# A change to a kernel

A Trainium2 kernel in Tile. Each change is traced through the code before it is run; then its result is given, and at the end why.

## The inputs

From the reference program:

~~~python
D_MODEL = 1024
BATCH = 1
SEQ = 256
DEPTH = 2
HEAD_DIM = 64
NA_HEADS = 8
NA_WIDTH = NA_HEADS * HEAD_DIM
GRID_W = 64
NA_KH_MAX = 8
NA_KW = 16
NA_QCOLS = 16
NA_KCOLS = NA_QCOLS + NA_KW
SW_HEADS = 8
SW_KV_HEADS = 2
SW_GROUP = SW_HEADS // SW_KV_HEADS
SW_WIDTH = SW_HEADS * HEAD_DIM
SW_KV_WIDTH = SW_KV_HEADS * HEAD_DIM
SW_WINDOW = 128
SW_BLOCK = 128
ROT_DIM = HEAD_DIM // 4
ROPE_THETA = 500000.0
OFF_QNA = NA_WIDTH
OFF_KNA = 2 * NA_WIDTH
OFF_VNA = 3 * NA_WIDTH
OFF_QSW = OFF_VNA + SW_WIDTH
OFF_KSW = OFF_QSW + SW_KV_WIDTH
OFF_VSW = OFF_KSW + SW_KV_WIDTH
N_BRANCHES = 2
PROJ_COLS = OFF_VSW + N_BRANCHES * D_MODEL
D_FF_DENSE = 2816
N_EXPERTS = 8
TOP_K = 2
D_FF_EXPERT = 3584
N_DENSE_LAYERS = (DEPTH + 1) // 2
N_MOE_LAYERS = DEPTH // 2
DEEPNORM_ALPHA = (2 * DEPTH) ** 0.25
DEEPNORM_BETA = (8 * DEPTH) ** -0.25
LN_EPS = 1e-5
NEG_INF = -1e30
kernel_name = "hybrid_natten_swa_moe_deepnorm"
~~~

The reference program's inputs, by name, type and shape:

~~~text
x: float32 [1, 256, 1024]
emb_ln_g: float32 [1024]
emb_ln_b: float32 [1024]
w_in: float32 [2, 1024, 4352]
b_gate: float32 [2, 2048]
na_rpb: float32 [2, 8, 15, 31]
sw_sink: float32 [2, 8]
w_branch_na: float32 [2, 512, 1024]
w_branch_sw: float32 [2, 512, 1024]
w_out: float32 [2, 1024, 1024]
ln1_g: float32 [2, 1024]
ln1_b: float32 [2, 1024]
ffn_w_gate: float32 [1, 1024, 2816]
ffn_w_up: float32 [1, 1024, 2816]
ffn_w_down: float32 [1, 2816, 1024]
moe_router: float32 [1, 1024, 8]
moe_w_gate: float32 [1, 8, 1024, 3584]
moe_w_up: float32 [1, 8, 1024, 3584]
moe_w_down: float32 [1, 8, 3584, 1024]
ln2_g: float32 [2, 1024]
ln2_b: float32 [2, 1024]
~~~

## The kernel

This version passes the check below.

~~~python
import math
from contextlib import ExitStack
import numpy as np
import concourse.bass as bass
import concourse.tile as tile
from concourse import mybir
from concourse.bass import ds
from concourse._compat import with_exitstack
F32 = mybir.dt.float32
F32R = mybir.dt.float32r
I32 = mybir.dt.int32
AF = mybir.ActivationFunctionType
OP = mybir.AluOpType
AX = mybir.AxisListType
S, D, DEPTH = 256, 1024, 2
KC = D // 128
HD = 64
NH = 8
GRID_W, NA_KW = 64, 16
PROJ = 4352
FD, FE, NE = 2816, 3584, 8
ALPHA = (2 * DEPTH) ** 0.25
EPS = 1e-5
NEG = -1e30
RPB_R, RPB_C = 15, 31
SLOTS = 128
C_COS, C_SIN, C_SWM, C_NAM, C_TRI, C_IOTA, C_ID, C_J, C_LOW, C_END = np.cumsum(
    [0, 16, 16, 512, 64, 128, 128, 128, 128, 64]).tolist()
def make_consts():
    c = np.zeros((128, C_END), np.float32)
    inv = np.float32(1.0) / (np.float32(500000.0) ** (np.arange(0, 16, 2, dtype=np.float32) / np.float32(16)))
    ang = np.arange(S, dtype=np.float32)[:, None] * inv[None, :].astype(np.float32)
    c[:, C_COS:C_SIN] = np.cos(ang).reshape(2, 128, 8).transpose(1, 0, 2).reshape(128, 16)
    c[:, C_SIN:C_SWM] = np.sin(ang).reshape(2, 128, 8).transpose(1, 0, 2).reshape(128, 16)
    q = np.arange(S)[:, None]
    k = np.arange(S)[None, :]
    m = np.where(np.abs(q - k) <= 128, 0.0, NEG).astype(np.float32)
    c[:, C_SWM:C_NAM] = m.reshape(2, 128, S).transpose(1, 0, 2).reshape(128, 512)
    qc = GRID_W - 1 - np.arange(128)[:, None] % GRID_W
    kc = np.arange(GRID_W)[None, :]
    st = np.clip(qc - NA_KW // 2, 0, GRID_W - NA_KW)
    c[:, C_NAM:C_TRI] = np.where((kc >= st) & (kc < st + NA_KW), 0.0, NEG)
    p = np.arange(128)
    c[:, C_TRI:C_IOTA] = (p[:, None] < p[None, :])
    c[:, C_IOTA:C_ID] = p[None, :] + 1
    c[:, C_ID:C_J] = np.eye(128)
    c[p, C_J + p + 63 - 2 * (p % 64)] = 1.0
    c[:, C_LOW:C_END] = (np.arange(8)[None, :] < np.arange(8)[:, None]).reshape(1, 64)
    return c
@with_exitstack
def tile_encoder(ctx: ExitStack, tc: tile.TileContext, x_in, emb_g, emb_b, w_in, b_gate, na_rpb, sw_sink,
                 w_bna, w_bsw, w_out, ln1_g, ln1_b, ffn_g, ffn_u, ffn_d, router, moe_g, moe_u, moe_d,
                 ln2_g, ln2_b, pcol_in, consts_in, out):
    nc = tc.nc
    pe, act, dve, pool = nc.tensor, nc.scalar, nc.vector, nc.gpsimd
    cp = ctx.enter_context(tc.tile_pool(name="consts", bufs=1))
    wp = ctx.enter_context(tc.tile_pool(name="weights", bufs=4))
    xp = ctx.enter_context(tc.tile_pool(name="xres", bufs=1))
    sp = ctx.enter_context(tc.tile_pool(name="small", bufs=4))
    pp = ctx.enter_context(tc.tile_pool(name="psum", bufs=4, space=bass.MemoryType.PSUM))
    def mm_bank():
        return pp.tile([128, 512], F32, tag="mm", name="mm")
    def acc_bank(i):
        return pp.tile([128, 512], F32, tag=f"a{i}", name=f"a{i}", bufs=1)
    flip = [0]
    def tr_bank():
        flip[0] ^= 1
        return acc_bank(2 + flip[0])
    def y_bank():
        flip[0] ^= 1
        return acc_bank(flip[0])
    xt = xp.tile([128, 2, D], F32, name="x")
    xsrc = x_in[0].rearrange("(t p) d -> p t d", p=128)
    nc.sync.dma_start(xt[:, 0], xsrc[:, 0])
    act.dma_start(xt[:, 1], xsrc[:, 1])
    cst = cp.tile([128, C_END], F32, name="cst")
    nc.sync.dma_start(cst, consts_in)
    pcol = cp.tile([128, 96], F32, name="pcol")
    act.dma_start(pcol, pcol_in)
    ident = cst[:, C_ID:C_J]
    rev = cst[:, C_J:C_LOW]
    tri = cst[:, C_TRI:C_IOTA]
    iota = cst[:, C_IOTA:C_ID]
    low = cst[:, C_LOW:C_END].rearrange("p (e f) -> p e f", e=NE)
    cos = cst[:, C_COS:C_SIN].rearrange("p (t f) -> p t f", t=2)
    sin = cst[:, C_SIN:C_SWM].rearrange("p (t f) -> p t f", t=2)
    swm = cst[:, C_SWM:C_NAM].rearrange("p (t k) -> p t k", t=2)
    nam = cst[:, C_NAM:C_TRI]
    sinks = cp.tile([128, DEPTH, NH], F32, name="sinks")
    pool.dma_start(sinks, sw_sink.rearrange("l h -> (l h)").partition_broadcast(128))
    revr = cp.tile([128, 128], F32R, name="revr")
    dve.tensor_copy(revr, rev)
    eps = cp.tile([128, 1], F32, name="eps")
    dve.memset(eps, EPS)
    hold = []
    def hold_back(n, a, v):
        hold[:] = [n, a.ins, v.ins]
    def load_w(src, a, b):
        raw = wp.tile([128, 2048], F32, tag="raw", name="raw")[:, :a * b].rearrange("p (a b) -> p a b", a=a)
        nc.sync.dma_start(raw, src)
        hi = wp.tile([128, 2048], F32R, tag="hi", name="hi")[:, :a * b].rearrange("p (a b) -> p a b", a=a)
        lo = wp.tile([128, 2048], F32R, tag="lo", name="lo")[:, :a * b].rearrange("p (a b) -> p a b", a=a)
        behind, after = hold and hold[0] <= 0, hold[1:]
        if hold:
            hold[0] -= 1
            if hold[0] < -8:
                hold.clear()
        with ExitStack() as es:
            if behind:
                es.enter_context(tc.issue_after(after[0]))
            act.activation(hi, raw, AF.Copy)
        with ExitStack() as es:
            if behind:
                es.enter_context(tc.issue_after(after[1]))
            dve.tensor_sub(lo, raw, hi)
        return hi, lo
    def mm3(o, lh, ll, rh, rl, first, last):
        pe.matmul(o, lh, rh, start=first, stop=False)
        pe.matmul(o, lh, rl, start=False, stop=False)
        pe.matmul(o, ll, rh, start=False, stop=last)
    def ln_stats(v):
        st = sp.tile([128, 2, 6], F32, name="bnst")
        mv = sp.tile([128, 2], F32, name="bnmv")
        rs = sp.tile([128, 1], F32, name="bnrs")
        for i in range(2):
            dve.bn_stats(st[:, i], v[:, i * 512:(i + 1) * 512])
        dve.bn_aggr(mv, st)
        act.activation(rs, mv[:, 1:2], AF.Sqrt, bias=eps)
        dve.reciprocal(rs, rs)
        return mv[:, 0:1], rs
    def ln_norm(v):
        mean, rs = ln_stats(v)
        dve.tensor_scalar(v, v, mean, rs, op0=OP.subtract, op1=OP.mult)
    def bcast(v):
        g = xp.tile([128, D], F32, tag="gb", name="gb", bufs=1)
        pool.dma_start(g, v.partition_broadcast(128))
        return g
    def ln_apply(x, gsrc, bsrc, eng):
        g = bcast(gsrc)
        for t in range(2):
            eng.tensor_mul(x[:, t], x[:, t], g)
        b = bcast(bsrc)
        for t in range(2):
            eng.tensor_add(x[:, t], x[:, t], b)
    def ln_col(ln, c):
        return pcol[:, ln * 16 + c:ln * 16 + c + 1], pcol[:, ln * 16 + 8 + c:ln * 16 + 9 + c]
    def to_xT(x, ln, full=None):
        if full is None:
            hi = xp.tile([128, KC, S], F32R, tag="xTh", name="xTh")
            lo = xp.tile([128, KC, S], F32R, tag="xTl", name="xTl")
        for c2 in range(KC // 2):
            ps = mm_bank().rearrange("p (c s) -> p c s", c=2)
            for t in range(2):
                for i in range(2):
                    c = 2 * c2 + i
                    pe.transpose(ps[:, i, t * 128:(t + 1) * 128], x[:, t, c * 128:(c + 1) * 128], ident)
            if full is not None:
                f = full[:, 2 * c2:2 * c2 + 2]
            else:
                f = sp.tile([128, 2, S], F32, tag="xTf", name="xTf", bufs=2)
            for i in range(2):
                c = 2 * c2 + i
                g, b = ln_col(ln, c)
                if full is not None and i:
                    dve.tensor_scalar(f[:, i], ps[:, i], g, b, op0=OP.mult, op1=OP.add)
                else:
                    a = act.activation(f[:, i], ps[:, i], AF.Identity, bias=b, scale=g)
            if full is None:
                dve.tensor_copy(hi[:, 2 * c2:2 * c2 + 2], f)
                v = dve.tensor_sub(lo[:, 2 * c2:2 * c2 + 2], f, hi[:, 2 * c2:2 * c2 + 2])
        if full is None:
            hold_back(2, a, v)
            return hi, lo
    def residual(x, accs):
        for t in range(2):
            for n in range(2):
                sl = x[:, t, n * 512:(n + 1) * 512]
                dve.scalar_tensor_tensor(sl, sl, ALPHA, accs[2 * t + n], op0=OP.mult, op1=OP.add)
            ln_norm(x[:, t])
    def mixer(l, xh, xl, x, mp):
        win = w_in[l].rearrange("(c p) n -> p c n", p=128)
        def proj_x(c0, n, evict):
            pss = [mm_bank() for _ in range(2)]
            for kh in range(2):
                wh, wl = load_w(win[:, kh * 4:kh * 4 + 4, c0:c0 + n], 4, n)
                for t in range(2):
                    for k in range(4):
                        c = kh * 4 + k
                        tk = slice(t * 128, (t + 1) * 128)
                        mm3(pss[t][:, :n], xh[:, c, tk], xl[:, c, tk], wh[:, k], wl[:, k], c == 0, c == 7)
            for t in range(2):
                evict(t, pss[t][:, :n])
        def proj_w(c0, evict):
            wh, wl = load_w(win[:, :, c0:c0 + 256], 8, 256)
            ps = mm_bank().rearrange("p (m s) -> p m s", m=2)
            for m in range(2):
                for c in range(KC):
                    cs = slice(m * 128, (m + 1) * 128)
                    mm3(ps[:, m], wh[:, c, cs], wl[:, c, cs], xh[:, c], xl[:, c], c == 0, c == 7)
            evict(ps)
        qksw = mp.tile([128, 2, 10, HD], F32, tag="qksw", name="qksw")
        vsw = mp.tile([128, 2, 2, HD], F32, name="vsw")
        vna = mp.tile([128, 2, NH, HD], F32, name="vna")
        qkT = mp.tile([128, 2, 4, S], F32, tag="qkT", name="qkT")
        qsT = mp.tile([128, 4, S], F32, name="qsT")
        ksT = mp.tile([128, 2, S], F32, name="ksT")
        gl = mp.tile([128, 16, S], F32, name="gl")
        def ev_kv(t, ps):
            act.activation(qksw[:, t, 8:10].rearrange("p h d -> p (h d)"), ps[:, :128], AF.Copy)
            act.activation(vsw[:, t].rearrange("p h d -> p (h d)"), ps[:, 128:256], AF.Copy)
        def ev_q(t, ps):
            act.activation(qksw[:, t, 0:8].rearrange("p h d -> p (h d)"), ps, AF.Copy, scale=0.125)
        proj_x(2048, 256, ev_kv)
        proj_x(1536, 512, ev_q)
        x1, x2 = qksw[:, :, :, 0:8], qksw[:, :, :, 8:16]
        cb = cos[:, :, None, :].to_broadcast([128, 2, 10, 8])
        sb = sin[:, :, None, :].to_broadcast([128, 2, 10, 8])
        rope = mp.tile([128, 3, 2, 10, 8], F32, tag="pt", name="rope", bufs=2)
        ra, rb, rc = (rope[:, i] for i in range(3))
        dve.tensor_mul(ra, x1, cb)
        dve.tensor_mul(rb, x2, sb)
        dve.tensor_mul(rc, x1, sb)
        dve.tensor_sub(x1, ra, rb)
        dve.tensor_mul(ra, x2, cb)
        dve.tensor_add(x2, ra, rc)
        kdup = mp.tile([128, 2, 2, 2, HD], F32, tag="pt", name="kdup", bufs=2)
        for i in range(2):
            dve.tensor_copy(kdup[:, :, :, i], qksw[:, :, 8:10])
        for c2 in range(3):
            ps = tr_bank().rearrange("p (c s) -> p c s", c=2)
            for i in range(2):
                for t in range(2):
                    ts = slice(t * 128, (t + 1) * 128)
                    src = qksw[:, t, 4 * c2 + 2 * i:4 * c2 + 2 * i + 2] if c2 < 2 else kdup[:, t, i]
                    pe.transpose(ps[:, i, ts], src.rearrange("p h d -> p (h d)"), ident)
            act.activation(qsT[:, 2 * c2:2 * c2 + 2] if c2 < 2 else ksT, ps, AF.Copy)
        def attend(c, qT, kT, v, sc, add, sink):
            nm = sp.tile([128, 4], F32, name="nm")
            src = []
            if add is None:
                nbh = mp.tile([128, 2, 2, S], F32R, tag="qksw", name="nbh")
            for i in range(2):
                pr = slice(i * 64, (i + 1) * 64)
                ps = mm_bank().rearrange("p (t s) -> p t s", t=2)
                if add is None:
                    nbl = sp.tile([128, 2, S], F32R, tag="xTf", name="nbl", bufs=2)
                    act.activation(nbh[:, i], sc[:, i], AF.Copy)
                    dve.tensor_sub(nbl, sc[:, i], nbh[:, i])
                    pe.matmul(ps, revr, nbh[:, i], start=True, stop=False)
                    pe.matmul(ps, revr, nbl, start=False, stop=False)
                for qt in range(2):
                    pe.matmul(ps[:, qt], qT[pr, qt * 128:(qt + 1) * 128], kT[pr], start=add is not None,
                              stop=add is not None or qt == 1)
                if add is None:
                    dve.reduce_max(nm[:, 2 * i:2 * i + 2], ps, axis=AX.X)
                    src += [ps[:, 0], ps[:, 1]]
                else:
                    dve.tensor_add(sc[:, i], ps, add)
            sc4 = sc.rearrange("p i t s -> p (i t) s")
            den = sp.tile([128, 4], F32, name="den")
            rec = sp.tile([128, 4], F32, name="rec")
            if add is not None:
                src = [sc4[:, j] for j in range(4)]
                dve.reduce_max(nm, sc4, axis=AX.X)
            if sink is not None:
                sk = sink.to_broadcast([128, 2, 2])
                dve.tensor_tensor(nm.rearrange("p (i t) -> p i t", i=2), nm.rearrange("p (i t) -> p i t", i=2), sk,
                                  op=OP.max)
            dve.tensor_scalar(nm, nm, -1.0, None, op0=OP.mult)
            for j in range(4):
                act.activation(sc4[:, j], src[j], AF.Exp, bias=nm[:, j:j + 1], accum_out=den[:, j:j + 1])
            if sink is not None:
                es = sp.tile([128, 4], F32, name="es")
                dve.tensor_tensor(es.rearrange("p (i t) -> p i t", i=2), nm.rearrange("p (i t) -> p i t", i=2), sk,
                                  op=OP.add)
                act.activation(es, es, AF.Exp)
                dve.tensor_add(den, den, es)
            dve.reciprocal(rec, den)
            dve.tensor_mul(sc4, sc4, rec[:, :, None].to_broadcast([128, 4, S]))
            yb = y_bank()[:, :S]
            pts = []
            for i in range(2):
                ps = tr_bank().rearrange("p (k s) -> p k s", k=2)
                for kc in range(2):
                    for qt in range(2):
                        pe.transpose(ps[:, kc, qt * 128:(qt + 1) * 128], sc[:, i, qt, kc * 128:(kc + 1) * 128], ident)
                pt = mp.tile([128, 2, S], F32, tag="pt", name="pt", bufs=2)
                act.activation(pt, ps, AF.Copy)
                pts.append(pt)
            for kc in range(2):
                for i in range(2):
                    pe.matmul(yb[i * 64:(i + 1) * 64], v(kc, i), pts[i][:, kc], start=kc == 0, stop=kc == 1)
            return yb
        def split_y(yb, yh, yl):
            act.activation(yh, yb, AF.Copy)
            dve.tensor_sub(yl, yb, yh)
        swh = mp.tile([128, 4, S], F32R, name="swh")
        swl = mp.tile([128, 4, S], F32R, name="swl")
        nah = mp.tile([128, 4, S], F32R, name="nah")
        nal = mp.tile([128, 4, S], F32R, name="nal")
        def sw_pair(c):
            sc = mp.tile([128, 2, 2, S], F32, tag="sc", name="sc", bufs=3)
            yb = attend(c, qsT[:, c], ksT[:, c // 2], lambda kc, i: vsw[:, kc, c // 2], sc, swm,
                        sinks[:, l, 2 * c:2 * c + 2, None])
            split_y(yb, swh[:, c], swl[:, c])
        def na_bias(c):
            sc = mp.tile([128, 2, 2, S], F32, tag="sc", name="nb", bufs=3)
            for qt in range(2):
                for r in range(2):
                    for i in range(2):
                        off = ((l * NH + 2 * c + i) * RPB_R + 7 - 2 * qt - r) * RPB_C + 15 - 63
                        src = bass.AP(tensor=na_rpb.tensor, offset=na_rpb.offset + off,
                                      ap=[[1, 64], [RPB_C, 4], [1, 64]])
                        pool.dma_start(sc[r * 64:(r + 1) * 64, i, qt].rearrange("p (k c) -> p k c", k=4), src)
            v = sc.rearrange("p i t (k c) -> p (i t k) c", k=4)
            pool.tensor_add(v, v, nam[:, None, :].to_broadcast([128, 16, 64]))
            return sc
        def na_pair(c, sc):
            yb = attend(c, qkT[:, 0, c], qkT[:, 1, c], lambda kc, i: vna[:, kc, 2 * c + i], sc, None, None)
            split_y(yb, nah[:, c], nal[:, c])
        nbs = {0: na_bias(0), 1: na_bias(1)}
        def ev_vna(t, ps):
            act.activation(vna[:, t].rearrange("p h d -> p (h d)"), ps, AF.Copy)
        sw_pair(0)
        proj_x(1024, 512, ev_vna)
        for c in range(4):
            if c:
                sw_pair(c)
            proj_w(c * 256, lambda ps, c=c: act.activation(
                qkT[:, c // 2, 2 * (c % 2):2 * (c % 2) + 2], ps, AF.Copy, scale=0.125 if c < 2 else 1.0))
        for j in range(8):
            if j % 2 == 0:
                c = j // 2
                na_pair(c, nbs.pop(c))
                if c < 2:
                    nbs[c + 2] = na_bias(c + 2)
            def ev_gate(ps, j=j):
                for m in range(2):
                    act.activation(gl[:, 2 * j + m], ps[:, m], AF.Identity,
                                   bias=pcol[:, 64 + l * 16 + 2 * j + m:65 + l * 16 + 2 * j + m])
            proj_w(2304 + j * 256, ev_gate)
        for i in range(2):
            sl = gl[:, 8 * i:8 * i + 8]
            act.activation(sl, sl, AF.Sigmoid)
        gl2 = gl.rearrange("p (b m) s -> p b m s", b=2)
        mh = xp.tile([128, KC, S], F32R, tag="xTh", name="mh")
        ml = xp.tile([128, KC, S], F32R, tag="xTl", name="ml")
        for n in range(2):
            ws = [load_w(wb[l].rearrange("(c p) n -> p c n", p=128)[:, :, n * 512:(n + 1) * 512], 4, 512)
                  for wb in (w_bna, w_bsw)]
            for mi in range(4):
                m = n * 4 + mi
                cs = slice(mi * 128, (mi + 1) * 128)
                ps = mm_bank().rearrange("p (b s) -> p b s", b=2)
                for b, (yh, yl) in enumerate(((nah, nal), (swh, swl))):
                    wh, wl = ws[b]
                    for c in range(4):
                        mm3(ps[:, b], wh[:, c, cs], wl[:, c, cs], yh[:, c], yl[:, c], c == 0, c == 3)
                tm = mp.tile([128, 2, S], F32, tag="pt", name="tm", bufs=2)
                dve.tensor_mul(tm, ps, gl2[:, :, m])
                dve.tensor_add(tm[:, 0], tm[:, 0], tm[:, 1])
                act.activation(mh[:, m], tm[:, 0], AF.Copy)
                dve.tensor_sub(ml[:, m], tm[:, 0], mh[:, m])
        wo = w_out[l].rearrange("(c p) n -> p c n", p=128)
        wos = [[load_w(wo[:, kh * 4:kh * 4 + 4, n * 512:(n + 1) * 512], 4, 512) for kh in range(2)] for n in range(2)]
        accs = [acc_bank(i) for i in range(4)]
        for t in range(2):
            tk = slice(t * 128, (t + 1) * 128)
            for n in range(2):
                for c in range(KC):
                    wh, wl = wos[n][c // 4]
                    mm3(accs[2 * t + n], mh[:, c, tk], ml[:, c, tk], wh[:, c % 4], wl[:, c % 4], c == 0, c == 7)
        residual(x, accs)
    def dense_ffn(x, xh, xl, fp):
        wg = ffn_g[0].rearrange("(c p) n -> p c n", p=128)
        wu = ffn_u[0].rearrange("(c p) n -> p c n", p=128)
        wd = ffn_d[0].rearrange("(c p) n -> p c n", p=128)
        accs = [acc_bank(i) for i in range(4)]
        NJ = FD // 256
        for j in range(NJ):
            gh, gl = load_w(wg[:, :, j * 256:(j + 1) * 256], 8, 256)
            uh, ul = load_w(wu[:, :, j * 256:(j + 1) * 256], 8, 256)
            hh = fp.tile([128, 2, S], F32R, name="hh", bufs=3)
            hl = fp.tile([128, 2, S], F32R, name="hl", bufs=3)
            for m in range(2):
                cs = slice(m * 128, (m + 1) * 128)
                ps = mm_bank().rearrange("p (b s) -> p b s", b=2)
                for b, (wh, wl) in enumerate(((gh, gl), (uh, ul))):
                    for c in range(KC):
                        mm3(ps[:, b], wh[:, c, cs], wl[:, c, cs], xh[:, c], xl[:, c], c == 0, c == 7)
                h = fp.tile([128, S], F32, name="h", bufs=3)
                act.activation(h, ps[:, 0], AF.Silu)
                dve.tensor_mul(h, h, ps[:, 1])
                act.activation(hh[:, m], h, AF.Copy)
                dve.tensor_sub(hl[:, m], h, hh[:, m])
            dh, dl = load_w(wd[:, 2 * j:2 * j + 2], 2, 1024)
            for t in range(2):
                tk = slice(t * 128, (t + 1) * 128)
                for n in range(2):
                    ns = slice(n * 512, (n + 1) * 512)
                    for m in range(2):
                        mm3(accs[2 * t + n], hh[:, m, tk], hl[:, m, tk], dh[:, m, ns], dl[:, m, ns],
                            j == 0 and m == 0, j == NJ - 1 and m == 1)
        residual(x, accs)
    for t in range(2):
        ln_norm(xt[:, t])
    xh, xl = to_xT(xt, 0)
    ln_apply(xt, emb_g, emb_b, pool)
    with tc.tile_pool(name="mix0", bufs=1) as mp:
        mixer(0, xh, xl, xt, mp)
    xh, xl = to_xT(xt, 1)
    ln_apply(xt, ln1_g[0], ln1_b[0], pool)
    with tc.tile_pool(name="ffn0", bufs=1) as fp:
        dense_ffn(xt, xh, xl, fp)
    xh, xl = to_xT(xt, 2)
    ln_apply(xt, ln2_g[0], ln2_b[0], pool)
    with tc.tile_pool(name="mix1", bufs=1) as mp:
        mixer(1, xh, xl, xt, mp)
    ep = ctx.enter_context(tc.tile_pool(name="moe", bufs=1))
    wr = ep.tile([128, KC, 32], F32, name="wr")
    pool.memset(wr, 0.0)
    pool.dma_start(wr[:, :, 0:NE], router[0].rearrange("(c p) e -> p c e", p=128))
    ones = ep.tile([128, 128], F32, name="ones")
    pool.memset(ones, 1.0)
    xth = ep.tile([128, 2, D], F32R, name="xth")
    xtl = ep.tile([128, 2, D], F32R, name="xtl")
    for t in range(2):
        act.activation(xth[:, t], xt[:, t], AF.Copy)
        dve.tensor_sub(xtl[:, t], xt[:, t], xth[:, t])
    xfull = xp.tile([128, KC, S], F32, tag="xTh", name="xfull")
    to_xT(xt, 3, full=xfull)
    ps = mm_bank()
    for c in range(KC):
        r = slice(32 * (c % 4), 32 * (c % 4) + 32)
        pe.matmul(ps[r, :S], wr[:, c], xfull[:, c], start=c < 4, stop=c >= 4)
    lgT = ep.tile([128, S], F32, name="lgT")
    dve.tensor_copy(lgT, ps[:, :S])
    ps = tr_bank().rearrange("p (t g e) -> p t g e", t=4, g=4)
    for t in range(2):
        pe.transpose(ps[:, t].rearrange("p g e -> p (g e)"), lgT[:, t * 128:(t + 1) * 128], ident)
    lg = ep.tile([128, 2, NE], F32, name="lg")
    dve.tensor_reduce(lg, ps[:, 0:2, :, 0:NE].rearrange("p t g e -> p t e g"), axis=AX.X, op=OP.add)
    gt = ep.tile([128, 2, NE, NE], F32, name="gt")
    eq = ep.tile([128, 2, NE, NE], F32, name="eq")
    this = lg[:, :, :, None].to_broadcast([128, 2, NE, NE])
    other = lg[:, :, None, :].to_broadcast([128, 2, NE, NE])
    dve.tensor_tensor(eq, other, this, op=OP.is_equal)
    dve.tensor_tensor(gt, other, this, op=OP.is_gt)
    dve.tensor_tensor(eq, eq, low[:, None].to_broadcast([128, 2, NE, NE]), op=OP.mult)
    dve.tensor_add(gt, gt, eq)
    rank = ep.tile([128, 2, NE], F32, name="rank")
    dve.tensor_reduce(rank, gt, axis=AX.X, op=OP.add)
    A = ep.tile([128, 2, NE], F32, name="A")
    dve.tensor_scalar(A, rank, 1.5, None, op0=OP.is_lt)
    ps = mm_bank()
    pe.matmul(ps[:, 0:8], tri, A[:, 0], start=True, stop=True)
    pe.matmul(ps[:, 8:16], ones, A[:, 0], start=True, stop=False)
    pe.matmul(ps[:, 8:16], tri, A[:, 1], start=False, stop=True)
    pe.matmul(ps[:, 16:24], ones, A[:, 0], start=True, stop=False)
    pe.matmul(ps[:, 16:24], ones, A[:, 1], start=False, stop=True)
    pos = ep.tile([128, 2, NE], F32, name="pos")
    dve.scalar_tensor_tensor(pos, ps[:, :16].rearrange("p (t e) -> p t e", t=2), 1.0, A, op0=OP.add, op1=OP.mult)
    cnt_f = ep.tile([128, NE], F32, name="cnt_f")
    act.activation(cnt_f, ps[:, 16:24], AF.Copy)
    def route_weights():
        oh = [ep.tile([128, 2, NE], F32, name=f"oh{i}") for i in range(2)]
        v = [ep.tile([128, 2], F32, name=f"v{i}") for i in range(2)]
        tmp = ep.tile([128, 2, NE], F32, name="rt_tmp")
        for i in range(2):
            dve.tensor_scalar(oh[i], rank, float(i), None, op0=OP.is_equal)
            dve.tensor_mul(tmp, oh[i], lg)
            dve.reduce_sum(v[i], tmp, axis=AX.X)
        w1 = ep.tile([128, 2], F32, name="w1")
        e2 = v[1]
        dve.tensor_sub(e2, v[1], v[0])
        act.activation(e2, e2, AF.Exp)
        dve.tensor_scalar(w1, e2, 1.0, None, op0=OP.add)
        dve.reciprocal(w1, w1)
        dve.tensor_mul(e2, e2, w1)
        comb = ep.tile([128, 2, NE], F32, name="comb")
        dve.tensor_mul(comb, oh[0], w1[:, :, None].to_broadcast([128, 2, NE]))
        dve.tensor_mul(tmp, oh[1], e2[:, :, None].to_broadcast([128, 2, NE]))
        dve.tensor_add(comb, comb, tmp)
        cmax = ep.tile([128, 1], F32, name="cmax")
        dve.reduce_max(cmax, cnt_f, axis=AX.X)
        cmi = ep.tile([128, 1], I32, name="cmi")
        dve.tensor_copy(cmi, cmax)
        return comb, cmi
    def gather(S_sel, n):
        gh = xp.tile([128, KC, 256], F32R, tag="xTh", name="geh")[:, :, :n]
        gl = xp.tile([128, KC, 256], F32R, tag="xTl", name="gel")[:, :, :n]
        for c2 in range(KC // 2):
            cs = slice(2 * c2, 2 * c2 + 2)
            ps = mm_bank().rearrange("p (c s) -> p c s", c=2)[:, :, :n]
            f = sp.tile([128, 2, S], F32, tag="xTf", name="gef", bufs=2)[:, :, :n]
            for i in range(2):
                c = 2 * c2 + i
                for k, src in enumerate((xth, xtl)):
                    for t in range(2):
                        pe.matmul(ps[:, i], src[:, t, c * 128:(c + 1) * 128], S_sel[:, t], start=k + t == 0,
                                  stop=k + t == 2)
                g, b = ln_col(3, c)
                act.activation(f[:, i], ps[:, i], AF.Identity, bias=b, scale=g)
            dve.tensor_copy(gh[:, cs], f)
            dve.tensor_sub(gl[:, cs], f, gh[:, cs])
        return gh, gl
    def select(S_sel, sl, pcols, base):
        for t in range(2):
            if base:
                dve.tensor_scalar(S_sel[:, t, sl], iota, float(base), pcols(t), op0=OP.add, op1=OP.is_equal)
            else:
                dve.tensor_scalar(S_sel[:, t, sl], iota, pcols(t), None, op0=OP.is_equal)
    NJ = FE // 512
    def expert_start(S_sel):
        ST = ep.tile([128, S], F32R, name="ST", bufs=2)
        ps = tr_bank()
        for t in range(2):
            pe.transpose(ps[:, t * 128:(t + 1) * 128], S_sel[:, t].bitcast(F32), ident)
        dve.tensor_copy(ST, ps[:, :S])
        return ST
    def gate_up(wg, wu, gh, gl, j):
        pss = []
        for w in (wg, wu):
            ps = mm_bank()
            for kh in range(2):
                wh, wl = load_w(w[:, kh * 4:kh * 4 + 4, j * 512:(j + 1) * 512], 4, 512)
                for k in range(4):
                    c = kh * 4 + k
                    mm3(ps, gh[:, c], gl[:, c], wh[:, k], wl[:, k], c == 0, c == 7)
            pss.append(ps)
        h = ep.tile([128, 512], F32, name="eh", bufs=2)
        act.activation(h, pss[0], AF.Silu)
        dve.tensor_mul(h, h, pss[1])
        return h
    def h_split(h):
        ps = tr_bank()
        for m in range(4):
            pe.transpose(ps[:, m * 128:(m + 1) * 128], h[:, m * 128:(m + 1) * 128], ident)
        hh = ep.tile([128, 512], F32R, tag="ehh", name="ehh", bufs=3)
        hl = ep.tile([128, 512], F32R, tag="ehl", name="ehl", bufs=3)
        act.activation(hh, ps, AF.Copy)
        dve.tensor_sub(hl, ps, hh)
        return hh, hl
    def down(wd, hh, hl, yb, j):
        for dhf in range(2):
            dh, dl = load_w(wd[:, 4 * j + 2 * dhf:4 * j + 2 * dhf + 2], 2, 1024)
            for k in range(2):
                m = 2 * dhf + k
                ms = slice(m * 128, (m + 1) * 128)
                for n in range(2):
                    ns = slice(n * 512, (n + 1) * 512)
                    mm3(yb[n], hh[:, ms], hl[:, ms], dh[:, k, ns], dl[:, k, ns],
                        j == 0 and m == 0, j == NJ - 1 and m == 3)
    def expert_end(ST, yb, ccols):
        ys = []
        for n in range(2):
            yh = ep.tile([128, 512], F32R, tag="ehh", name="yeh", bufs=3)
            yl = ep.tile([128, 512], F32R, tag="ehl", name="yel", bufs=3)
            act.activation(yh, yb[n], AF.Copy)
            dve.tensor_sub(yl, yb[n], yh)
            ys.append((yh, yl))
        for t in range(2):
            tk = slice(t * 128, (t + 1) * 128)
            for n in range(2):
                ns = slice(n * 512, (n + 1) * 512)
                ps = mm_bank()
                pe.matmul(ps, ST[:, tk], ys[n][0], start=True, stop=False)
                pe.matmul(ps, ST[:, tk], ys[n][1], start=False, stop=True)
                dve.scalar_tensor_tensor(xt[:, t, ns], ps, ccols(t), xt[:, t, ns], op0=OP.mult, op1=OP.add)
    mgv = moe_g[0].rearrange("e (c p) n -> p e c n", p=128)
    muv = moe_u[0].rearrange("e (c p) n -> p e c n", p=128)
    mdv = moe_d[0].rearrange("e (c p) n -> p e c n", p=128)
    def pair_start(pi):
        Sp = ep.tile([128, 2, 256], F32R, name="Sp", bufs=2)
        for i in range(2):
            e = 2 * pi + i
            select(Sp, slice(i * 128, (i + 1) * 128), lambda t: pos[:, t, e:e + 1], 0)
        return Sp, gather(Sp, 256)
    pair = pair_start(0)
    comb, cmi = route_weights()
    ln_apply(xt, ln1_g[1], ln1_b[1], pool)
    for t in range(2):
        pool.tensor_scalar(xt[:, t], xt[:, t], ALPHA, None, op0=OP.mult)
    late = None
    for e in range(NE):
        Sp, (gh, gl) = pair
        hs = slice(e % 2 * 128, e % 2 * 128 + 128)
        for j in range(NJ):
            h = gate_up(mgv[:, e], muv[:, e], gh[:, :, hs], gl[:, :, hs], j)
            if j == NJ - 1 and e % 2 and e + 1 < NE:
                pair = pair_start(e // 2 + 1)
            if late:
                late()
            if j == 0:
                ST = expert_start(Sp[:, :, hs])
                yb = [acc_bank(n) for n in range(2)]
            def late(e=e, j=j, h=h, ST=ST, yb=yb):
                hh, hl = h_split(h)
                down(mdv[:, e], hh, hl, yb, j)
                if j == NJ - 1:
                    expert_end(ST, yb, lambda t: comb[:, t, e:e + 1])
    late()
    gf = xp.tile([128, D], F32, tag="gb", name="gf", bufs=1)
    bf = ep.tile([128, D], F32, name="bf")
    pool.dma_start(gf, ln2_g[1].partition_broadcast(128))
    pool.dma_start(bf, ln2_b[1].partition_broadcast(128))
    cnt = nc.values_load(cmi[0:1, 0:1], min_val=0, max_val=S)
    with tc.If(cnt > SLOTS):
        with tc.For_i(0, NE, 1) as e:
            pe_col = ep.tile([128, 2, 1], F32, name="pe_col")
            ce_col = ep.tile([128, 2, 1], F32, name="ce_col")
            dve.tensor_copy(pe_col, pos[:, :, ds(e, 1)])
            dve.tensor_copy(ce_col, comb[:, :, ds(e, 1)])
            Sp = ep.tile([128, 2, 256], F32R, name="Sp", bufs=2)
            select(Sp, slice(0, 128), lambda t: pe_col[:, t], SLOTS)
            gh, gl = gather(Sp[:, :, 0:128], 128)
            wg, wu, wd = (w[:, ds(e, 1)].rearrange("p e c n -> p (e c) n") for w in (mgv, muv, mdv))
            ST = expert_start(Sp[:, :, 0:128])
            yb = [acc_bank(n) for n in range(2)]
            for j in range(NJ):
                hh, hl = h_split(gate_up(wg, wu, gh, gl, j))
                down(wd, hh, hl, yb, j)
            expert_end(ST, yb, lambda t: ce_col[:, t])
    ov = out[0].rearrange("(t p) d -> p t d", p=128)
    for t in range(2):
        mean, rs = ln_stats(xt[:, t])
        for n in range(2):
            ns = slice(n * 512, (n + 1) * 512)
            v = xt[:, t, ns]
            dve.scalar_tensor_tensor(v, v, mean, gf[:, ns], op0=OP.subtract, op1=OP.mult)
            dve.scalar_tensor_tensor(v, v, rs, bf[:, ns], op0=OP.mult, op1=OP.add)
            nc.sync.dma_start(ov[:, t, ns], v)
_INS = ["x", "emb_ln_g", "emb_ln_b", "w_in", "b_gate", "na_rpb", "sw_sink", "w_branch_na", "w_branch_sw", "w_out",
        "ln1_g", "ln1_b", "ffn_w_gate", "ffn_w_up", "ffn_w_down", "moe_router", "moe_w_gate", "moe_w_up",
        "moe_w_down", "ln2_g", "ln2_b"]
_OUTS = [((1, S, D), "float32")]
def kernel(**inputs):
    import numpy as _np
    import concourse.bacc as _bacc
    import concourse.tile as _tile
    from concourse import mybir as _mybir
    from concourse.bass_utils import run_bass_kernel_spmd as _run
    nc = _bacc.Bacc("TRN2", target_bir_lowering=False, num_devices=1)
    arrays, args = {}, []
    cols = [inputs["emb_ln_g"], inputs["emb_ln_b"]]
    for w, l in (("ln1", 0), ("ln2", 0), ("ln1", 1)):
        cols += [inputs[w + "_g"][l], inputs[w + "_b"][l]]
    cols += [v for v in inputs["b_gate"]]
    laid = {"consts": make_consts(),
            "pcol": _np.ascontiguousarray(_np.concatenate([_np.asarray(v).reshape(-1, 128) for v in cols]).T)}
    for name in _INS + ["pcol", "consts"]:
        a = laid[name] if name in laid else _np.ascontiguousarray(inputs[name])
        arrays[f"in_{name}_dram"] = a
        args.append(nc.dram_tensor(f"in_{name}_dram", a.shape, _mybir.dt.from_np(a.dtype), kind="ExternalInput").ap())
    for i, (shape, dtype) in enumerate(_OUTS):
        dt = _mybir.dt.from_np(_np.dtype(dtype))
        args.append(nc.dram_tensor(f"out_{i}_dram", shape, dt, kind="ExternalOutput").ap())
    with _tile.TileContext(nc) as tc:
        tile_encoder(tc, *args)
    r = _run(nc, [arrays], core_ids=[0])
    return r.results[0]["out_0_dram"]
~~~

## The check

Each version is built for the chip and then run in the instruction-level simulator with its race detector on. The run must end, and the outputs must be finite and agree with the reference within bounds. A version can fail by a data race, a semaphore race, a deadlock, NaN or inf, wrong values, a read of memory that it has not written, or a refusal by the build. The simulator fills memory that was never written with NaN and refuses most reads of bytes that still belong to an earlier tile. Tile gives a tile its slot at its first write; tiles of one tag take their slots in the order in which the code first writes them, while other ready work may be reordered; a deadlock over slots is found when the kernel is built. The race detector takes semaphore waits and drains, with what follows from them, as order. Queue order serves between TensorE's matmuls and transposes, except in the row-tile case below; on another engine it does not order a compute instruction's write after an earlier compute instruction's read, whatever the distance. It also counts as data races, when nothing orders them, two engines on one PSUM bank and 32-partition quadrant, reads included; two matmuls from different row tiles of one tiling mode into one bank and quadrant; and two Pool instructions in which different Q7 cores both read or both write the same 16 partitions, the cores being counted from each operand's start partition. A wait on an engine's compute instruction covers its earlier compute instructions. Most reads of SBUF or PSUM bytes last written under another tensor's name are refused, padding included.

## Change 1, to the kernel above

~~~diff
--- before.py
+++ after.py
@@ -8,6 +8,7 @@
 from concourse._compat import with_exitstack
 F32 = mybir.dt.float32
 F32R = mybir.dt.float32r
+BF16 = mybir.dt.bfloat16
 I32 = mybir.dt.int32
 AF = mybir.ActivationFunctionType
 OP = mybir.AluOpType
@@ -95,8 +96,15 @@
     hold = []
     def hold_back(n, a, v):
         hold[:] = [n, a.ins, v.ins]
+    extra = []
+    turn = [0]
+    def raw_tile():
+        turn[0] += 1
+        if extra and turn[0] % 8 < 4:
+            return extra[0].tile([128, 2048], F32, tag="xraw", name="xraw")
+        return wp.tile([128, 2048], F32, tag="raw", name="raw")
     def load_w(src, a, b):
-        raw = wp.tile([128, 2048], F32, tag="raw", name="raw")[:, :a * b].rearrange("p (a b) -> p a b", a=a)
+        raw = raw_tile()[:, :a * b].rearrange("p (a b) -> p a b", a=a)
         nc.sync.dma_start(raw, src)
         hi = wp.tile([128, 2048], F32R, tag="hi", name="hi")[:, :a * b].rearrange("p (a b) -> p a b", a=a)
         lo = wp.tile([128, 2048], F32R, tag="lo", name="lo")[:, :a * b].rearrange("p (a b) -> p a b", a=a)
@@ -118,6 +126,7 @@
         pe.matmul(o, lh, rh, start=first, stop=False)
         pe.matmul(o, lh, rl, start=False, stop=False)
         pe.matmul(o, ll, rh, start=False, stop=last)
+    sq = []
     def ln_stats(v):
         st = sp.tile([128, 2, 6], F32, name="bnst")
         mv = sp.tile([128, 2], F32, name="bnmv")
@@ -125,21 +134,21 @@
         for i in range(2):
             dve.bn_stats(st[:, i], v[:, i * 512:(i + 1) * 512])
         dve.bn_aggr(mv, st)
-        act.activation(rs, mv[:, 1:2], AF.Sqrt, bias=eps)
+        sq[:] = [act.activation(rs, mv[:, 1:2], AF.Sqrt, bias=eps)]
         dve.reciprocal(rs, rs)
         return mv[:, 0:1], rs
     def ln_norm(v):
         mean, rs = ln_stats(v)
-        dve.tensor_scalar(v, v, mean, rs, op0=OP.subtract, op1=OP.mult)
-    def bcast(v):
-        g = xp.tile([128, D], F32, tag="gb", name="gb", bufs=1)
-        pool.dma_start(g, v.partition_broadcast(128))
-        return g
+        return sq[0], dve.tensor_scalar(v, v, mean, rs, op0=OP.subtract, op1=OP.mult)
+    def bcast(gsrc, bsrc):
+        gb = raw_tile().rearrange("p (a b) -> p a b", a=2)
+        pool.dma_start(gb[:, 0], gsrc.partition_broadcast(128))
+        pool.dma_start(gb[:, 1], bsrc.partition_broadcast(128))
+        return gb[:, 0], gb[:, 1]
     def ln_apply(x, gsrc, bsrc, eng):
-        g = bcast(gsrc)
+        g, b = bcast(gsrc, bsrc)
         for t in range(2):
             eng.tensor_mul(x[:, t], x[:, t], g)
-        b = bcast(bsrc)
         for t in range(2):
             eng.tensor_add(x[:, t], x[:, t], b)
     def ln_col(ln, c):
@@ -176,8 +185,10 @@
             for n in range(2):
                 sl = x[:, t, n * 512:(n + 1) * 512]
                 dve.scalar_tensor_tensor(sl, sl, ALPHA, accs[2 * t + n], op0=OP.mult, op1=OP.add)
-            ln_norm(x[:, t])
-    def mixer(l, xh, xl, x, mp):
+            a, v = ln_norm(x[:, t])
+        hold_back(2, a, v)
+    def mixer(l, xh, xl, x, mp, close_attention):
+        ap = open_pool("att%d" % l, 1, "right")
         win = w_in[l].rearrange("(c p) n -> p c n", p=128)
         def proj_x(c0, n, evict):
             pss = [mm_bank() for _ in range(2)]
@@ -198,12 +209,12 @@
                     cs = slice(m * 128, (m + 1) * 128)
                     mm3(ps[:, m], wh[:, c, cs], wl[:, c, cs], xh[:, c], xl[:, c], c == 0, c == 7)
             evict(ps)
-        qksw = mp.tile([128, 2, 10, HD], F32, tag="qksw", name="qksw")
-        vsw = mp.tile([128, 2, 2, HD], F32, name="vsw")
-        vna = mp.tile([128, 2, NH, HD], F32, name="vna")
-        qkT = mp.tile([128, 2, 4, S], F32, tag="qkT", name="qkT")
-        qsT = mp.tile([128, 4, S], F32, name="qsT")
-        ksT = mp.tile([128, 2, S], F32, name="ksT")
+        qksw = ap.tile([128, 2, 10, HD], F32, tag="qksw", name="qksw")
+        vsw = ap.tile([128, 2, 2, HD], F32, name="vsw")
+        vna = ap.tile([128, 2, NH, HD], F32, name="vna")
+        qkT = ap.tile([128, 2, 4, S], F32, tag="qkT", name="qkT")
+        qsT = ap.tile([128, 4, S], F32, name="qsT")
+        ksT = ap.tile([128, 2, S], F32, name="ksT")
         gl = mp.tile([128, 16, S], F32, name="gl")
         def ev_kv(t, ps):
             act.activation(qksw[:, t, 8:10].rearrange("p h d -> p (h d)"), ps[:, :128], AF.Copy)
@@ -215,7 +226,7 @@
         x1, x2 = qksw[:, :, :, 0:8], qksw[:, :, :, 8:16]
         cb = cos[:, :, None, :].to_broadcast([128, 2, 10, 8])
         sb = sin[:, :, None, :].to_broadcast([128, 2, 10, 8])
-        rope = mp.tile([128, 3, 2, 10, 8], F32, tag="pt", name="rope", bufs=2)
+        rope = ap.tile([128, 3, 2, 10, 8], F32, tag="pt", name="rope", bufs=2)
         ra, rb, rc = (rope[:, i] for i in range(3))
         dve.tensor_mul(ra, x1, cb)
         dve.tensor_mul(rb, x2, sb)
@@ -223,7 +234,7 @@
         dve.tensor_sub(x1, ra, rb)
         dve.tensor_mul(ra, x2, cb)
         dve.tensor_add(x2, ra, rc)
-        kdup = mp.tile([128, 2, 2, 2, HD], F32, tag="pt", name="kdup", bufs=2)
+        kdup = ap.tile([128, 2, 2, 2, HD], F32, tag="pt", name="kdup", bufs=2)
         for i in range(2):
             dve.tensor_copy(kdup[:, :, :, i], qksw[:, :, 8:10])
         for c2 in range(3):
@@ -238,7 +249,7 @@
             nm = sp.tile([128, 4], F32, name="nm")
             src = []
             if add is None:
-                nbh = mp.tile([128, 2, 2, S], F32R, tag="qksw", name="nbh")
+                nbh = ap.tile([128, 2, 2, S], F32R, tag="qksw", name="nbh")
             for i in range(2):
                 pr = slice(i * 64, (i + 1) * 64)
                 ps = mm_bank().rearrange("p (t s) -> p t s", t=2)
@@ -284,7 +295,7 @@
                 for kc in range(2):
                     for qt in range(2):
                         pe.transpose(ps[:, kc, qt * 128:(qt + 1) * 128], sc[:, i, qt, kc * 128:(kc + 1) * 128], ident)
-                pt = mp.tile([128, 2, S], F32, tag="pt", name="pt", bufs=2)
+                pt = ap.tile([128, 2, S], F32, tag="pt", name="pt", bufs=2)
                 act.activation(pt, ps, AF.Copy)
                 pts.append(pt)
             for kc in range(2):
@@ -299,12 +310,12 @@
         nah = mp.tile([128, 4, S], F32R, name="nah")
         nal = mp.tile([128, 4, S], F32R, name="nal")
         def sw_pair(c):
-            sc = mp.tile([128, 2, 2, S], F32, tag="sc", name="sc", bufs=3)
+            sc = ap.tile([128, 2, 2, S], F32, tag="sc", name="sc", bufs=3)
             yb = attend(c, qsT[:, c], ksT[:, c // 2], lambda kc, i: vsw[:, kc, c // 2], sc, swm,
                         sinks[:, l, 2 * c:2 * c + 2, None])
             split_y(yb, swh[:, c], swl[:, c])
         def na_bias(c):
-            sc = mp.tile([128, 2, 2, S], F32, tag="sc", name="nb", bufs=3)
+            sc = ap.tile([128, 2, 2, S], F32, tag="sc", name="nb", bufs=3)
             for qt in range(2):
                 for r in range(2):
                     for i in range(2):
@@ -339,6 +350,7 @@
                     act.activation(gl[:, 2 * j + m], ps[:, m], AF.Identity,
                                    bias=pcol[:, 64 + l * 16 + 2 * j + m:65 + l * 16 + 2 * j + m])
             proj_w(2304 + j * 256, ev_gate)
+        close_attention(ap)
         for i in range(2):
             sl = gl[:, 8 * i:8 * i + 8]
             act.activation(sl, sl, AF.Sigmoid)
@@ -356,7 +368,7 @@
                     wh, wl = ws[b]
                     for c in range(4):
                         mm3(ps[:, b], wh[:, c, cs], wl[:, c, cs], yh[:, c], yl[:, c], c == 0, c == 3)
-                tm = mp.tile([128, 2, S], F32, tag="pt", name="tm", bufs=2)
+                tm = sp.tile([128, 2, S], F32, tag="xTf", name="tm", bufs=2)
                 dve.tensor_mul(tm, ps, gl2[:, :, m])
                 dve.tensor_add(tm[:, 0], tm[:, 0], tm[:, 1])
                 act.activation(mh[:, m], tm[:, 0], AF.Copy)
@@ -371,6 +383,12 @@
                     wh, wl = wos[n][c // 4]
                     mm3(accs[2 * t + n], mh[:, c, tk], ml[:, c, tk], wh[:, c % 4], wl[:, c % 4], c == 0, c == 7)
         residual(x, accs)
+    pools = {}
+    def open_pool(name, bufs, side):
+        es = ExitStack()
+        p = es.enter_context(tc.tile_pool(name=name, bufs=bufs, side=side, reuse_waits="tile"))
+        pools[name] = es
+        return p
     def dense_ffn(x, xh, xl, fp):
         wg = ffn_g[0].rearrange("(c p) n -> p c n", p=128)
         wu = ffn_u[0].rearrange("(c p) n -> p c n", p=128)
@@ -407,21 +425,27 @@
     xh, xl = to_xT(xt, 0)
     ln_apply(xt, emb_g, emb_b, pool)
     with tc.tile_pool(name="mix0", bufs=1) as mp:
-        mixer(0, xh, xl, xt, mp)
+        mixer(0, xh, xl, xt, mp, lambda ap: pools["att0"].close())
     xh, xl = to_xT(xt, 1)
     ln_apply(xt, ln1_g[0], ln1_b[0], pool)
     with tc.tile_pool(name="ffn0", bufs=1) as fp:
         dense_ffn(xt, xh, xl, fp)
     xh, xl = to_xT(xt, 2)
     ln_apply(xt, ln2_g[0], ln2_b[0], pool)
-    with tc.tile_pool(name="mix1", bufs=1) as mp:
-        mixer(1, xh, xl, xt, mp)
-    ep = ctx.enter_context(tc.tile_pool(name="moe", bufs=1))
+    def prefetch_room(ap):
+        pools["att1"].close()
+        extra.append(open_pool("wextra", 4, "right"))
+        ctx.push(pools["wextra"])
+    with tc.tile_pool(name="mix1", bufs=1, reuse_waits="tile") as mp:
+        mixer(1, xh, xl, xt, mp, prefetch_room)
+    ep = ctx.enter_context(tc.tile_pool(name="moe", bufs=1, reuse_waits="tile"))
     wr = ep.tile([128, KC, 32], F32, name="wr")
     pool.memset(wr, 0.0)
     pool.dma_start(wr[:, :, 0:NE], router[0].rearrange("(c p) e -> p c e", p=128))
-    ones = ep.tile([128, 128], F32, name="ones")
+    ones = ep.tile([128, 128], BF16, name="ones")
     pool.memset(ones, 1.0)
+    trib = ep.tile([128, 128], BF16, name="trib")
+    pool.tensor_copy(trib, tri)
     xth = ep.tile([128, 2, D], F32R, name="xth")
     xtl = ep.tile([128, 2, D], F32R, name="xtl")
     for t in range(2):
@@ -450,14 +474,16 @@
     dve.tensor_add(gt, gt, eq)
     rank = ep.tile([128, 2, NE], F32, name="rank")
     dve.tensor_reduce(rank, gt, axis=AX.X, op=OP.add)
+    Ab = ep.tile([128, 2, NE], BF16, name="Ab")
+    dve.tensor_scalar(Ab, rank, 1.5, None, op0=OP.is_lt)
     A = ep.tile([128, 2, NE], F32, name="A")
     dve.tensor_scalar(A, rank, 1.5, None, op0=OP.is_lt)
     ps = mm_bank()
-    pe.matmul(ps[:, 0:8], tri, A[:, 0], start=True, stop=True)
-    pe.matmul(ps[:, 8:16], ones, A[:, 0], start=True, stop=False)
-    pe.matmul(ps[:, 8:16], tri, A[:, 1], start=False, stop=True)
-    pe.matmul(ps[:, 16:24], ones, A[:, 0], start=True, stop=False)
-    pe.matmul(ps[:, 16:24], ones, A[:, 1], start=False, stop=True)
+    pe.matmul(ps[:, 0:8], trib, Ab[:, 0], start=True, stop=True)
+    pe.matmul(ps[:, 8:16], ones, Ab[:, 0], start=True, stop=False)
+    pe.matmul(ps[:, 8:16], trib, Ab[:, 1], start=False, stop=True)
+    pe.matmul(ps[:, 16:24], ones, Ab[:, 0], start=True, stop=False)
+    pe.matmul(ps[:, 16:24], ones, Ab[:, 1], start=False, stop=True)
     pos = ep.tile([128, 2, NE], F32, name="pos")
     dve.scalar_tensor_tensor(pos, ps[:, :16].rearrange("p (t e) -> p t e", t=2), 1.0, A, op0=OP.add, op1=OP.mult)
     cnt_f = ep.tile([128, NE], F32, name="cnt_f")
@@ -600,10 +626,7 @@
                 if j == NJ - 1:
                     expert_end(ST, yb, lambda t: comb[:, t, e:e + 1])
     late()
-    gf = xp.tile([128, D], F32, tag="gb", name="gf", bufs=1)
-    bf = ep.tile([128, D], F32, name="bf")
-    pool.dma_start(gf, ln2_g[1].partition_broadcast(128))
-    pool.dma_start(bf, ln2_b[1].partition_broadcast(128))
+    gf, bf = bcast(ln2_g[1], ln2_b[1])
     cnt = nc.values_load(cmi[0:1, 0:1], min_val=0, max_val=S)
     with tc.If(cnt > SLOTS):
         with tc.For_i(0, NE, 1) as e:
~~~

### Trace

**1. Hunks in diff order.**
- `BF16` name is added.
- `raw_tile()` picks tag `raw` (pool `weights`) or tag `xraw` (pool `wextra`) by `turn[0] % 8`; `load_w` uses it.
- `sq` records the Sqrt; `ln_norm` returns two instructions.
- `bcast` puts both vectors in one 2048-float raw tile; tag `gb` goes.
- `residual` now calls `hold_back(2, a, v)`.
- `mixer` opens `att{l}` on the right; `qksw`, `vsw`, `vna`, `qkT`, `qsT`, `ksT`, `pt`, `sc`, `nbh` move there.
- `close_attention(ap)` comes after the gate loop; `tm` moves to `sp` tag `xTf`.
- `open_pool` and `prefetch_room` are added, with `reuse_waits="tile"` on some pools.
- `ones`, `trib`, `Ab` are bf16 and feed the counting matmuls.
- `gf, bf` come from `bcast`.

**2. Names.** `mixer` uses `open_pool` and `pools`, both defined later in the body but before `mixer(0, ...)` runs, so the closures resolve. `ctx.push(pools["wextra"])` receives an ExitStack, which has `__exit__`. Both calls in `ln_norm` return objects whose `.ins` is used the same way in `to_xT`.

**3. Space, in bytes per partition.**
- Constants: 4736 + 384 + 64 + 512 + 32 = 5728.
- Weights: 3 × 4 × 8192 = 98304.
- `xres`: 3 × 8192 = 24576, with `gb` gone.
- `small`: `bnst` 256, `bnmv` 128, `bnrs` 128, `xTf` 4096, four small tags 512, total 5120.
- Base sum: 133728. The Trainium skill's SBUF page gives about 208 KiB usable, leaving about 79,100.

Mixer: `gl` 16384 plus four 4096 tiles is 32768. Attention: 5120 + 1024 + 4096 + 8192 + 4096 + 2048 + 4096 + 12288 = 40960. Together 73728, which fits.

MoE: `wr` 1024, `ones` and `trib` 512, `xth`/`xtl` 16384, `lgT` 1024, `lg` through `cnt_f` 1344, routing tiles 416, `ST` 2048, `eh` 4096, `ehh`/`ehl` 12288, `Sp` 4096, the two column tiles 64. That is 43296; with `wextra` 32768 it is 76064. It fits with about 3,000 to spare. A few small builder constants would not consume that.

**4. Are attention tiles used after the pool closes?** After `close_attention(ap)` the code reads `gl2`, `nah`, `nal`, `swh`, `swl`, all from `mp`. The only later `pt` user was `tm`, now `sp.tile(..., tag="xTf", name="tm", bufs=2)`, 2048 bytes like `f` and `nbl`. The last `na_pair` is at j = 6, before the close. No read remains.

**5. Overlap of regions.** With the right end at about 212,800, `att1` starts at about 171,900; `wextra` starts at about 180,100. `ep` reaches 133728 + 43296 = 177024, so it covers ground of both `mix1` and `att1`. First writes there must wait for the old tiles. The internals of `reuse_waits="tile"` are not printed; its name and Tile's tracking of releases say that a new tile waits for the old tiles it covers. `mix1` closes while `wextra` is open, but they stand on opposite sides; each side stays last-in first-out, and `ep` leaves `ctx` before `wextra`.

**6. Raw slots by number.** The embedding `bcast` is turn 1. Mixer 0 has 18 + 4 + 4 = 26 loads, turns 2 to 27; next `bcast` 28; dense FFN 33 loads, 29 to 61; `bcast` 62; mixer 1 attention and gates, 63 to 80. All of these are `raw`, since `extra` is empty. Turns 81, 82, 83 give remainders 1, 2, 3: `xraw`. Turns 84 to 87 are `raw`, 88 is `xraw`. The MoE `bcast` is 89, `xraw`. Experts take 8 × 42 = 336 loads, 90 to 425. The final `bcast` is 426, remainder 2: `xraw`.

**7. Can the final tile starve the loop?** `gf, bf` hold one of four `xraw` slots until after the `If`, while the body traces turns 427 to 468. If slots rotated strictly, a body tile would wait for a reader after the loop. The existing `sc` tag answers this: `nbs` 0 and 1 hold two of three slots while `sw_pair(0)` to `sw_pair(3)` all go through the third. Slots therefore come from free ones, and three remain. The body's raw tiles are each read by one ACT and one DVE instruction of the body, so none crosses the back edge.

**8. Slot cycles for the other broadcasts.** At turn 89 the Pool DMAs wait for an `xraw` slot, freed by mixer 1's earlier conversions. The multiplies wait for readers of `xt`: `xth`, `xtl` and the router transposes, all earlier in code. Nothing there needs expert weights. At turns 28 and 62 the earlier loads likewise finish without the new tile. Program order is a valid schedule for every tag, and first writes in a tag keep it.

**9. `hold_back` in `residual`.** After mixer 0 and the dense FFN, `to_xT` replaces it at once. After mixer 1, `to_xT(..., full=xfull)` does not, so loads 90 and 91 are free and load 92 onward are queued behind the second Sqrt and the second normalisation. Those depend only on `wos` loads 85 to 88, already earlier. The edges point backward; no cycle.

**10. Both broadcast halves.** `gb[:, 0]` and `gb[:, 1]` are each 1024 floats, written by separate DMAs and read under the same tile; every byte read is written. The Pool arithmetic starts at partition 0 for all operands, so each Q7 core keeps to its own 16 partitions.

**11. bf16 counting.** `trib` is a Pool SBUF copy of 0/1, `ones` is 1.0, `Ab` is a comparison result: all exact in bf16. Both matmul operands are bf16 in every call. Sums, at most 256, form in fp32 PSUM, as the skill's TensorE page says. `Ab` is not an accumulation output. `pos` still multiplies by fp32 `A`. The three column groups run one after the other: a later `start=True` clears bits of groups already finished, and 8:16 and 16:24 each have their second matmul directly after the first. The PSUM page's bit rule is met.

**12. `xTf` reuse.** `nbl` users precede `tm`, and `tm` precedes the next `f`. The last reader of each `tm` is the `ml` subtraction, which needs only `mh` of the same m. Two slots suffice.

**13. Weighing.** No fault is found. The riskiest access is the first write of `ep` and `xraw` tiles over `att1` bytes; what closes it is Tile's tracking of releases, by which a new tile waits for the old tiles it covers. The held `xraw` slot across the loop comes second, and the margin of about 3,000 bytes third. The forecast is a pass.

Verdict before the run: it passes the check (chance of passing: 83 in 100).

### Result

The version deadlocked.

~~~text
DeadlockException: Deadlock detected!
Tile xraw_13023 (needed by I-12937, BassTileConditionalBlock from kernel.py::631) is waiting for a slot of tag 'xraw' (without tag= or offset=, a tile's tag is its name) of pool 'wextra' (bufs=4); only 1 of that tag's slots is held (by xraw_12920), but this control-flow block can't start until as many are free as its body uses.
If the tiles on a line above must be live at the same time, raise bufs= for their tag or give some of them another tag.
  line 681, in kernel: with _tile.TileContext(nc) as tc:
~~~

## Trying a fix

The message says that the conditional block needs as many free slots of `xraw` as its body uses, while `xraw_12920` holds one of four; `xraw_13023` is the tile that waits. By step 6's count `gf, bf = bcast(ln2_g[1], ln2_b[1])` is turn 426, remainder 2, so it takes `xraw`, and its readers come after the `If`. The body's 42 loads are turns 427 to 468, about half of them `xraw`, enough to use all four slots. Three can never suffice, since the fourth is released only after the block. The changed `bcast` line set this off; step 7 wrongly accepted three. A repair can separate the held tile's tag from the body's. Emptying `extra` after the broadcast does so, keeps the early prefetch, and needs no extra bytes.

~~~diff
--- before.py
+++ after.py
@@ -628,4 +628,5 @@
     late()
     gf, bf = bcast(ln2_g[1], ln2_b[1])
+    extra.clear()
     cnt = nc.values_load(cmi[0:1, 0:1], min_val=0, max_val=S)
     with tc.If(cnt > SLOTS):
~~~

With `extra` empty, every load in the body takes tag `raw`, as in the passing kernel, and its four slots can all be free before the block. The final broadcast still takes one `xraw` slot and may hold it to the end. The pool stays open through `ctx`, so space stays at the traced total. The remaining risk is a fault hidden by the build stop, mainly over reused `att1` bytes; a pass is likely. Chance of passing: 88 in 100.

The patched version passed the check.

The run confirms that, once the body takes no `xraw` slot, the held broadcast tile no longer blocks the `If`; the patched version was not run on a chip. `extra.clear()` cures the fault for the check and adds no order edge. It gives up the wider staging inside the overflow loop, whose loads share the four `raw` slots while three `xraw` slots stand idle. The eight main experts keep both tags.

## Why change 1 failed

The rule that decides the case comes from the message: for a tag whose slots are held only by tiles that the body does not use, a control-flow block starts only when as many slots of the tag are free as its body uses. It fits with Tile scheduling everything inside an `If` block as one discrete unit.

The first kernel met the rule by its tags. There `gf` had tag `gb` and `bf` its own tag in `moe`, neither of which the body uses, and the body's raw loads had `raw` to themselves.

On a chip. The build stops while the instructions are being ordered, so no program exists and nothing reaches a chip.

The trace in hindsight. Step 7 found the right tile, slot and turns, then closed with "Slots therefore come from free ones, and three remain." It took the `sc` tag as proof, but `sw_pair` runs in straight-line code, where one free slot lets the next tile go ahead. That a body tile does not cross the back edge says nothing about the entry to the block. The close of step 8, "Program order is a valid schedule for every tag", fails for `xraw` too: in program order the block comes before the last readers of the held tile. Step 9 is wrong in one word: the second Sqrt and normalisation do not depend "only" on loads 85 to 88, since `mh` also rests on loads 81 to 84 and on earlier ones. All of these come before load 92, so the edges still point backward.

The printed code showed the conflict: a tile written before `with tc.If(cnt > SLOTS)`, read after it, and sharing a four-slot tag with the body's loads. The first kernel's separate tags for `gf` and `bf` were the contrast to weigh.

Step 13 ranked this risk second and still forecast a pass. The turn count of step 6 and the byte sums of step 3 hold on recount. The patched version leaves that space total as it was, and it passed.

To carry over. When a change makes a tile that is written before a control-flow block such as `tc.If`, and read only after it, share a tag with the body, count the slots the body uses of that tag and require them all to be free beside the held one. Progress with the remaining slots in straight-line code does not answer this.
